# A change to a kernel

A Trainium2 kernel in raw Bass. Each change is traced through the code before it is run; then its result is given, and at the end why.

## The inputs

From the reference program:

~~~python
D_MODEL = 1024
BATCH = 1
SEQ = 256
DEPTH = 2
CHUNK = 64
QBLK = 128
N_ATTN_HEADS = 8
ATTN_HEAD_DIM = 64
N_IDX_HEADS = 8
IDX_HEAD_DIM = 64
TOPK_MAX = 256
N_GLA_HEADS = 4
GLA_HEAD_K = 64
GLA_HEAD_V = 128
GLA_GATE_RANK = 16
GLA_GATE_TAU = 16.0
D_FF = 2816
PLE_DIM = 256
EPS = 1e-6
ATTN_W = N_ATTN_HEADS * ATTN_HEAD_DIM
IDX_Q_W = N_IDX_HEADS * IDX_HEAD_DIM
GLA_K_W = N_GLA_HEADS * GLA_HEAD_K
GLA_V_W = N_GLA_HEADS * GLA_HEAD_V
SPLIT_SIZES = (ATTN_W, ATTN_W, ATTN_W, IDX_Q_W, IDX_HEAD_DIM, N_IDX_HEADS,
               GLA_K_W, GLA_K_W, GLA_V_W, GLA_V_W, GLA_GATE_RANK, D_MODEL, D_MODEL)
W_IN = 5720
kernel_name = "hybrid_dsa_gla_macaron_ple"
_drawn_inputs = setup_inputs
def setup_inputs(seed: int = 0) -> dict:
    key = jax.random.key(seed)
    ks = jax.random.split(key, 24)
    nrm = lambda k, shape, fan: jax.random.normal(k, shape, jnp.float32) * (fan ** -0.5)
    gain = lambda k, shape: 1.0 + 0.01 * jax.random.normal(k, shape, jnp.float32)
    L = DEPTH
    return {
        "x": jax.random.normal(ks[0], (BATCH, SEQ, D_MODEL), jnp.float32),
        "p": jax.random.normal(ks[1], (DEPTH, BATCH, SEQ, PLE_DIM), jnp.float32),
        "w_in": nrm(ks[2], (L, D_MODEL, W_IN), D_MODEL),
        "gla_gate_w2": nrm(ks[3], (L, GLA_GATE_RANK, GLA_K_W), GLA_GATE_RANK),
        "gla_gate_b": 0.1 * jax.random.normal(ks[4], (L, GLA_K_W), jnp.float32),
        "gla_norm": gain(ks[5], (L, GLA_HEAD_V)),
        "w_branch_a": nrm(ks[6], (L, ATTN_W, D_MODEL), ATTN_W),
        "w_branch_b": nrm(ks[7], (L, GLA_V_W, D_MODEL), GLA_V_W),
        "w_out": nrm(ks[8], (L, D_MODEL, D_MODEL), D_MODEL),
        "norm_ff1": gain(ks[9], (L, D_MODEL)),
        "norm_mix": gain(ks[10], (L, D_MODEL)),
        "norm_ff2": gain(ks[11], (L, D_MODEL)),
        "norm_ple": gain(ks[12], (L, D_MODEL)),
        "ff1_w_gate": nrm(ks[13], (L, D_MODEL, D_FF), D_MODEL),
        "ff1_w_up": nrm(ks[14], (L, D_MODEL, D_FF), D_MODEL),
        "ff1_w_down": nrm(ks[15], (L, D_FF, D_MODEL), D_FF),
        "ff2_w_gate": nrm(ks[16], (L, D_MODEL, D_FF), D_MODEL),
        "ff2_w_up": nrm(ks[17], (L, D_MODEL, D_FF), D_MODEL),
        "ff2_w_down": nrm(ks[18], (L, D_FF, D_MODEL), D_FF),
        "ple_w_proj": nrm(ks[19], (L, PLE_DIM, D_MODEL), PLE_DIM),
        "ple_w_gate": nrm(ks[20], (L, D_MODEL, D_MODEL), D_MODEL),
        "norm_final": gain(ks[21], (D_MODEL,)),
    }
def setup_inputs(seed=0):
    import zlib
    import numpy as np
    out = dict(_drawn_inputs(seed))
    spreads = {}
    factors = {'gla_gate_b': 3.043,
     'gla_norm': 8.0,
     'norm_ff1': 4.909,
     'norm_mix': 3.511,
     'norm_ff2': 8.0,
     'norm_ple': 8.0,
     'norm_final': 5.49}
    for name, (base, spread) in spreads.items():
        noise = np.random.default_rng([zlib.crc32(name.encode()), seed]).standard_normal(out[name].shape)
        drawn = base * np.exp(spread * noise) if base else spread * noise
        out[name] = __import__('jax').numpy.asarray(drawn.astype(out[name].dtype))
    for name, factor in factors.items():
        out[name] = (out[name] * factor).astype(out[name].dtype)
    return out
~~~

## The kernel

This version passes the check below. Parts that the changes do not touch are left out, as marked.

~~~python
from contextlib import ExitStack
import numpy as np
import concourse.bass as bass
from concourse import mybir
F32 = mybir.dt.float32
F32R = mybir.dt.float32r
ACT = mybir.ActivationFunctionType
ALU = mybir.AluOpType
AX_X = mybir.AxisListType.X
P = 128
EPS = 1e-6
N_FF = 11
FF1 = 0
MIX = 3 * N_FF
AV, SMALL, IQ, GQ, GK, AQ, AK, GV, GR = MIX, MIX + 2, MIX + 3, MIX + 5, MIX + 6, MIX + 7, MIX + 9, MIX + 11, MIX + 13
MGA, MGB, BRA, BRB, WOUT = MIX + 15, MIX + 19, MIX + 23, MIX + 25, MIX + 27
FF2 = WOUT + 4
PROJ = FF2 + 3 * N_FF
PGATE = PROJ + 1
CHUNKS = PGATE + 4
# ... lines 21 to 26 stand in the diff
LO_PLACE = 128
MOVING_PLACE = 192
BEFORE_HB = 96
TURNS = CHUNKS // SLOTS
assert CHUNKS % SLOTS == 0
# ... lines 32 to 43 left out
BANK_OF = {j: i % MIX_BANKS for i, j in enumerate(JOBS[:JOBS.index("mg0")])}
# ... lines 45 to 51 left out
FILLED_JOBS = [j for j in JOBS if not j.startswith(BY_CHUNK) and j not in ("ya1", "ya3", "yb1", "yb3")]
FILLS = [sum(1 for j in FILLED_JOBS if BANK_OF[j] == b) for b in range(MIX_BANKS)]
FILL_OF = {j: sum(1 for i in FILLED_JOBS[:n + 1] if BANK_OF[i] == BANK_OF[j]) for n, j in enumerate(FILLED_JOBS)}
STEPS = [(qt, r, m) for qt in range(2) for m in range(2) for r in range(2)]
# ... lines 56 to 62 stand in the diff
        def sb(name, shape, dt=F32):
            line = 16
            held = ctx.enter_context(nc.sbuf_tensor(name, [*shape[:-1], -(-shape[-1] // line) * line], dt))
            return held[(slice(None),) * (len(shape) - 1) + (slice(0, shape[-1]),)]
        def sem(name):
            return ctx.enter_context(nc.semaphore(name))
        psum = ctx.enter_context(nc.psum_tensor("psum", [P, 8, 512], F32))
        bank = [psum[:, b, :] for b in range(8)]
        sb("lead", [P, 96])
        x = sb("x", [P, 8, T])
        raw = sb("raw", [P, SLOTS, 2048])
        w_hi = sb("w_hi", [P, SLOTS, 2048], F32R)
        sb("before_w_lo", [P, LO_PLACE // 4])
        w_lo = sb("w_lo", [P, SLOTS, 2048], F32R)
        sb("before_hA", [P, (MOVING_PLACE - LO_PLACE) % 512 // 4])
        hA = [sb(f"hA_{part}", [P, 8, T], F32R) for part in ("hi", "lo")]
# ... lines 79 to 81 left out
        consts = sb("consts", [P, P + 6 * 64 + 512])
        silu = sb("silu", [P, 512])
        hidden = sb("hidden", [P, 2, 512])
        rb = sb("rb", [P, T])
        total = sb("total", [P, T])
        diag = sb("diag", [P, 2, P])
        ones = sb("ones", [P, P])
# ... lines 89 to 91 left out
        gate_sum, gate_act, up_sum, gated_up = (gates[:, 2 * i:2 * i + 2, :] for i in range(4))
# ... lines 93 to 98 left out
        squared = silu[:, :].rearrange("p (c t) -> p c t", t=T)
# ... lines 100 to 103 left out
        gains = sb("gains", [P, 5, 8])
# ... lines 105 to 120 left out
        with ExitStack() as over:
            over.enter_context(nc.sbuf_tensor("before_hB", [P, BEFORE_HB], F32))
            hB = [over.enter_context(nc.sbuf_tensor(f"hB_{part}", [P, 8, T], F32R)) for part in ("hi", "lo")]
            hid = [over.enter_context(nc.sbuf_tensor(f"hid_{part}", [P, 22, T], F32R)) for part in ("hi", "lo")]
        relu = sb("relu", [P, 2, 512])
# ... lines 126 to 141 left out
        qlev = sb("qlev", [P, 512])
        klev = sb("klev", [P, 512])
        qdec = sb("qdec", [P, 512])
        amat = sb("amat", [P, 2, 512])
# ... lines 146 to 151 stand in the diff
        reset = consts[:, P + 6 * 64:P + 6 * 64 + 512]
        def both(t):
            return t.unsqueeze(1).to_broadcast([P, 2, t.shape[-1]])
        def high(pair):
            return psum[:, pair:pair + 2, 0:T]
        landed = [sem(f"landed{s}") for s in range(SLOTS)]
        hi_ready = [sem(f"hi_ready{s}") for s in range(SLOTS)]
        lo_ready = [sem(f"lo_ready{s}") for s in range(SLOTS)]
        chunk_done = [sem(f"chunk_done{s}") for s in range(SLOTS)]
# ... lines 161 to 166 stand in the diff
        layer_landed = sem("layer_landed")
        p_landed = sem("p_landed")
        w2_zeroed = sem("w2_zeroed")
        half_ready = sem("half_ready")
        ones_ready = sem("ones_ready")
        x_done = sem("x_done")
# ... lines 173 to 175 left out
        sq_added = sem("sq_added")
# ... lines 177 to 182 left out
        gate_scaled = sem("gate_scaled")
        silu_done = sem("silu_done")
        up_scaled = sem("up_scaled")
        hidden_done = sem("hidden_done")
        hidden_hi = sem("hidden_hi")
        hidden_lo = sem("hidden_lo")
        acc_ready = sem("acc_ready")
        p_hi = sem("p_hi")
# ... lines 191 to 196 stand in the diff
        tile_hi = sem("tile_hi")
        last_squares = sem("last_squares")
        final_scaled = sem("final_scaled")
        out_ready = sem("out_ready")
# ... lines 201 to 227 left out
        pe_ticks, dve_ticks, pool_ticks, sp_ticks = (sem(f"{e}_ticks") for e in ("pe", "dve", "pool", "sp"))
        START = 1
        def start_counts(eng, sems):
            for s in sems:
                eng.sem_inc(s, START)
        def wait_stands_alone(eng, ticks):
            eng.sem_inc(ticks, 1)
        def turn(L, n, g=0):
            return n % SLOTS, L * TURNS + n // SLOTS + g + 1
        def wait_drained(eng, L, job):
            eng.wait_ge(drained[BANK_OF[job]], L * PER_BANK[BANK_OF[job]] + INDEX_OF[job] + 1 + START)
        def wait_filled(eng, L, job):
            eng.wait_ge(filled[BANK_OF[job]], L * FILLS[BANK_OF[job]] + FILL_OF[job])
        def wait_free(eng, L, job):
            eng.wait_ge(drained[BANK_OF[job]], L * PER_BANK[BANK_OF[job]] + INDEX_OF[job] + START)
        def of_norm(L, k, pair):
            return (L * 4 + k) * 4 + pair
        def piece(i):
            return slice(512 * i, 512 * i + 512)
        block = ctx.enter_context(nc.Block())
        @block.sync
# ... lines 249 to 266 stand in the diff
                sp.dma_start(gnorm[:, :], a["gla_norm"][L].rearrange("(o n) -> o n", o=1).to_broadcast([P, P])
                             ).then_inc(layer_landed, 16)
                for n in range(SLOTS, CHUNKS if last else CHUNKS + SLOTS):
                    chunk(L, n)
                    if n == FF2 + 8:
                        sp.wait_ge(hidden_lo, L * 22 + 12)
                        wait_stands_alone(sp, sp_ticks)
                        sp.dma_start(p_in, a["p"][L]).then_inc(p_landed, 16)
            for i in range(4):
# ... lines 276 to 287 stand in the diff
                sp.wait_ge(out_ready, i + 1)
                sp.dma_start(out[:, 2 * i:2 * i + 2, :], final[:, 2 * i:2 * i + 2, :]).then_inc(stored, 16)
            sp.wait_ge(stored, 64)
        @block.tensor
        def _(pe):
            def operands(L, n, g=0):
                s, t = turn(L, n, g)
                pe.wait_ge(lo_ready[s], t + START)
                return s
# ... lines 297 to 300 left out
            def by_columns(s, o, h):
                wh, wl = (w[:, s, :].rearrange("p (k n) -> p k n", n=256) for w in (w_hi, w_lo))
                for c in range(2):
                    for k in range(8):
                        mm = three(o[:, c * T:(c + 1) * T], wh[:, k, c * P:(c + 1) * P], wl[:, k, c * P:(c + 1) * P],
                                   h[0][:, k, :], h[1][:, k, :], k == 0, k == 7)
                mm.then_inc(chunk_done[s], 1)
            def pairs(s, first, h, c, ks):
                wh, wl = (w[:, s, :].rearrange("p (k n) -> p k n", n=256) for w in (w_hi, w_lo))
                for k in ks:
                    mm = three(bank[first + c][:, 0:T], wh[:, k, c * P:(c + 1) * P], wl[:, k, c * P:(c + 1) * P],
                               h[0][:, k, :], h[1][:, k, :], k == 0, k == 7)
                return mm
            def by_pairs(s, first, h):
                pairs(s, first, h, 0, range(8))
                pairs(s, first, h, 1, range(8)).then_inc(chunk_done[s], 1)
            def by_tokens(s, o, h, ks, first, last, ahead=None):
# ... lines 318 to 324 left out
                return mm.then_inc(chunk_done[s], 1)
            def token_sums(L, k, b):
                pe.wait_ge(sq_added, of_norm(L, k, 4) + START)
                for t in range(2):
                    mm = pe.matmul(bank[b][:, T + t:T + t + 1], total[:, t * P:(t + 1) * P], ones[:, 0:1], start=True, stop=True)
                mm.then_inc(sums_done, 1)
            def spread(L, k, b):
                pe.wait_ge(diag_done, L * 4 + k + 1)
                pe.matmul(bank[b][:, 0:T], ones[:, :], diag[:, :, :].rearrange("p a t -> p (a t)"), start=True, stop=True
                          ).then_inc(rb_sum, 1)
            def ffn(L, off, f, h):
                F = L * 22 + f * 11
                k = 2 * f
                s = operands(L, off) if f else turn(L, off)[0]
                for m in range(4):
                    if f == 0 and m < 3:
                        pe.wait_ge(piece_lo, L * 3 + m + 1)
                    elif f == 0:
                        operands(L, off)
                    pe.wait_ge(h_ready, of_norm(L, k, m + 1))
# ... lines 345 to 362 stand in the diff
                    for u in range(8):
                        m, k = divmod(8 * c + u, 22)
                        if m == 0 and k == 0:
                            pe.wait_ge(hidden_lo, F + 10)
                            pe.wait_ge(rb_ready, L * 4 + 2 * f + 1)
                        if m == 0 and k == 20:
                            pe.wait_ge(hidden_lo, F + 11)
                        if m >= 2 and k == 0:
                            pe.wait_ge(x_done, L * 16 + 8 * f + m - 1)
                        for i in range(2):
                            mm = three(bank[DOWN_BANKS[m] + i][:, 0:T], wh[:, u, i * P:(i + 1) * P], wl[:, u, i * P:(i + 1) * P],
# ... lines 374 to 376 left out
                    mm.then_inc(chunk_done[s], 1)
            def mix(L):
# ... lines 379 to 399 left out
                def tiles_ready(k):
                    if k % 2 == 0:
                        pe.wait_ge(h_ready, of_norm(L, 1, k // 2 + 1))
                av = lambda t: bank[BANK_OF[f"av{t}"]]
                by_tokens(operands(L, AV), av, hA, range(0, 4), True, False, tiles_ready)
                token_sums(L, 1, 6)
                by_tokens(operands(L, AV + 1), av, hA, range(4, 8), False, True, tiles_ready)
                spread(L, 1, 6)
                chunk(SMALL, "small")
                chunk(IQ, "iq0")
                chunk(IQ + 1, "iq1")
                wait_drained(pe, L, "small")
                wait_free(pe, L, "wi")
                pe.wait_ge(const_landed, 32)
                for t in range(2):
                    mm = pe.transpose(bank[BANK_OF["wi"]][:, t * P:(t + 1) * P], ikT[:, 1, t * P:(t + 1) * P], ident)
                done(mm, "wi")
                for j in range(0, 8, 2):
                    if j < 4:
                        wait_drained(pe, L, f"iq{j // 2}")
# ... lines 420 to 422 left out
                pe.wait_ge(layer_landed, (L + 1) * 64)
                wait_free(pe, L, "glog")
                for c in range(2):
                    mm = pe.matmul(bank[BANK_OF["glog"]][:, c * T:(c + 1) * T], w2[:, c * P:(c + 1) * P], ikT[0:24, 1, :],
# ... lines 427 to 519 left out
                def gla_out(t):
# ... lines 521 to 529 left out
                    for pair in range(2):
                        for c in chunks:
                            at = (2 * pair + t) * P + 64 * (c % 2)
# ... lines 533 to 578 left out
                for i in range(4):
# ... lines 580 to 584 left out
                    if i == 0:
# ... lines 586 to 589 left out
                        mm.then_inc(chunk_done[s], 1)
                        continue
                    if i == 3:
                        pe.wait_ge(x_done, L * 16 + 5)
                    by_pairs(s, first, hB)
            def embed(L):
                s = operands(L, PROJ)
                pe.wait_ge(p_lo, L + 1)
                wh, wl = (w[:, s, :].rearrange("p (k n) -> p k n", n=1024) for w in (w_hi, w_lo))
                for m in range(8):
                    for k in range(2):
                        mm = three(bank[m // 2][:, (m % 2) * T:(m % 2 + 1) * T], wh[:, k, m * P:(m + 1) * P], wl[:, k, m * P:(m + 1) * P],
                                   pT_hi_[:, k, :], pT_lo_[:, k, :], k == 0, k == 1)
                mm.then_inc(chunk_done[s], 1)
                token_sums(L, 3, 7)
                for i in range(4):
                    s = operands(L, PGATE + i)
                    if i == 0:
# ... lines 608 to 631 stand in the diff
        def _(act):
            steps = [0]
            def step(L, ins):
                ins.then_inc(scalar_step, 1)
                steps[0] += 1
                act.wait_ge(scalar_step, L * SCALAR_STEPS + steps[0])
            def split(L, n, g=0):
                s, t = turn(L, n, g)
                act.wait_ge(landed[s], t * 16)
                act.wait_ge(chunk_done[s], t - 1 + START)
                act.activation(w_hi[:, s, :], raw[:, s, :], ACT.Copy).then_inc(hi_ready[s], 1)
            def chunk_products(L, n, g=0):
                s, t = turn(L, n, g)
                act.wait_ge(chunk_done[s], t + START)
            def take_pair(L, k, m, h):
                if k:
                    act.wait_ge(x_done, L * 16 + 4 * (k - 1) + m + 1)
                if k == 1 and m == 0:
                    act.wait_ge(layer_landed, (L + 1) * 64)
                for c in (2 * m, 2 * m + 1):
                    dst = final[:, c, :] if h is None else h[0][:, c, :]
                    ins = act.activation(dst, x[:, c, :], ACT.Copy, scale=gains[:, k, c:c + 1])
                ins.then_inc(h_hi_ready, 1)
                act.wait_ge(sq_added, of_norm(L, k, m) + START)
                act.activation(squared[:, :, :], x[:, 2 * m:2 * m + 2, :], ACT.Square).then_inc(sq_done, 1)
            def split_pieces(L, n):
                s, t = turn(L, n)
                act.wait_ge(landed[s], t * 16)
                act.wait_ge(chunk_done[s], t - 1 + START)
                for i in range(4):
                    act.activation(w_hi[:, s, piece(i)], raw[:, s, piece(i)], ACT.Copy).then_inc(piece_hi if i < 3 else hi_ready[s], 1)
            def take_rb(L, k, b):
                act.wait_ge(rb_sum, L * 4 + k + 1)
                act.activation(rb[:, :], bank[b][:, 0:T], ACT.Copy).then_inc(rb_ready, 1)
            def ffn(L, off, f, k, h):
                F = L * 22 + f * 11
# ... lines 668 to 689 left out
            def mix(L):
# ... lines 691 to 742 left out
                def exps(j):
# ... lines 744 to 747 left out
                    for i in range(2):
                        ins = act.activation(prob[:, j % 2, i * nk:(i + 1) * nk], relu[:, j % 2, i * nk:(i + 1) * nk], ACT.Exp,
# ... lines 750 to 788 left out
                for q in range(4):
# ... lines 790 to 793 left out
                    for pair in range(2):
                        h = 2 * pair + hh
                        ins = act.activation(go[:, t, h * P:(h + 1) * P], bank[BANK_OF[f"go{q}"]][:, pair * P:(pair + 1) * P],
                                             ACT.Square, accum_out=gss[:, 4 * t + h:4 * t + h + 1])
                    ins.then_inc(gss_done, 1)
                for t in range(2):
                    wait_filled(act, L, f"gT{t}")
                    act.activation(obT_hi[:, :, t * P:(t + 1) * P], bank[BANK_OF[f"gT{t}"]][:, :].rearrange("p (h t) -> p h t", h=4),
                                   ACT.Copy).then_inc(gT_hi_ready, 1)
# ... lines 803 to 805 left out
                for i in range(4):
                    act.wait_ge(merged, L * 4 + i + 1)
                    act.activation(hB[0][:, 2 * i:2 * i + 2, :], gate_b[:, 2 * i:2 * i + 2, :], ACT.Copy).then_inc(merged_hi, 1)
# ... lines 809 to 815 left out
            def embed(L, last):
                split(L, PROJ + 3)
                take_rb(L, 3, 7)
                for i in range(3):
                    n = PGATE + i
                    act.wait_ge(pgate_scaled, L * 4 + i + 1)
                    act.activation(gate_act, gate_sum, ACT.Tanh, scale=0.5).then_inc(pgate_tanh, 1)
                    if n + 3 == CHUNKS and not last:
                        split_pieces(L, n + 3)
                    elif n + 3 < CHUNKS or not last:
                        split(L, n + 3)
                    take_pair(L, 4, i, None if last else hB)
# ... lines 828 to 848 stand in the diff
                mix(L)
                ffn(L, FF2, 1, 3, hA)
                embed(L, last)
                assert steps[0] == SCALAR_STEPS, steps
                steps[0] = 0
            act.wait_ge(half_ready, 1)
            act.activation(rsum[:, 0, :], half_neg[:, 0:2], ACT.Copy)
            act.wait_ge(gain_landed, 16)
            def first_squares(m):
                act.wait_ge(sq_added, of_norm(0, 0, m) + START)
                act.activation(squared[:, :, :], x[:, 2 * m:2 * m + 2, :], ACT.Square).then_inc(sq_done, 1)
            for m in range(4):
                act.wait_ge(x_landed[m], 16)
                for c in (2 * m, 2 * m + 1):
                    ins = act.activation(hB[0][:, c, :], x[:, c, :], ACT.Copy, scale=gains[:, 0, c:c + 1])
                ins.then_inc(h_hi_ready, 1)
                act.wait_ge(piece_landed[m] if m < 3 else landed[0], 16)
# ... lines 866 to 875 stand in the diff
        def _(pool):
            steps = [0]
            def step(L, ins):
                ins.then_inc(pool_step, 1)
                steps[0] += 1
                pool.wait_ge(pool_step, L * POOL_STEPS + steps[0])
            def root(L, out_, done):
                pool.tensor_tensor(out_, out_, half_neg[:, 0:out_.shape[1]], ALU.pow).then_inc(done, 1)
            def norm(L, k, pairs=4):
                for m in range(pairs):
                    pool.wait_ge(sq_done, of_norm(L, k, m + 1))
                    if m == 0:
                        pool.tensor_tensor(total[:, :], squared[:, 0, :], squared[:, 1, :], ALU.add).then_inc(sq_added, 1)
                    else:
                        pool.wait_ge(sq_added, of_norm(L, k, m) + START)
                        step(L, pool.tensor_tensor(total[:, :], total[:, :], squared[:, 0, :], ALU.add))
                        pool.tensor_tensor(total[:, :], total[:, :], squared[:, 1, :], ALU.add).then_inc(sq_added, 1)
# ... lines 893 to 896 left out
            pool.memset(ones[:, :], 1.0).then_inc(ones_ready, 1)
# ... lines 898 to 901 left out
            def layer(L, last):
# ... lines 903 to 905 left out
                pool.tensor_tensor(klev[:, :], gkT[:, :], lev[:, :], ALU.mult).then_inc(lev_ready, 1)
                pool.tensor_tensor(qdec[:, :], gqT[:, :], qdec[:, :], ALU.mult).then_inc(lev_ready, 1)
                for j in range(7):
                    if j < 6:
# ... lines 910 to 912 left out
                        pool.tensor_tensor(qlev[:, :], gqT[:, :], lev[:, :], ALU.mult).then_inc(lev_ready, 1)
                    if j:
                        for hh in range(2):
# ... lines 916 to 918 left out
                            at = amat[:, hh, :].rearrange("p (n w) -> p n w", w=1 << j)[:, :, 1 << j - 1:1 << j]
                            pool.tensor_tensor(at, at, masked[:, hh, 0:256].rearrange("p (n w) -> p n w", w=1 << j - 1), ALU.add
                                               ).then_inc(masked_added, 1)
                for t in range(2):
# ... lines 923 to 925 left out
                    step(L, pool.tensor_scalar(gr, gss[:, 4 * t:4 * t + 4], 1.0 / P, EPS, ALU.mult, ALU.add))
                    root(L, gr, grstd_done)
                norm(L, 2)
                norm(L, 3)
# ... lines 930 to 936 stand in the diff
        def _(dve):
            steps = [0]
            def step(L, ins):
                ins.then_inc(vector_step, 1)
                steps[0] += 1
                dve.wait_ge(vector_step, L * VECTOR_STEPS + steps[0])
            def split(L, n, g=0):
                s, t = turn(L, n, g)
                dve.wait_ge(hi_ready[s], t)
                dve.tensor_tensor(w_lo[:, s, :], raw[:, s, :], w_hi[:, s, :].bitcast(F32), ALU.subtract).then_inc(lo_ready[s], 1)
            def chunk_products(L, n, g=0):
                s, t = turn(L, n, g)
                dve.wait_ge(chunk_done[s], t + START)
            def split_pieces(L, n):
                s, t = turn(L, n)
                for i in range(4):
                    if i < 3:
                        dve.wait_ge(piece_hi, (L + 1) * 3 + i + 1)
                    else:
                        dve.wait_ge(hi_ready[s], t)
                    dve.tensor_tensor(w_lo[:, s, piece(i)], raw[:, s, piece(i)], w_hi[:, s, piece(i)].bitcast(F32), ALU.subtract
                                      ).then_inc(piece_lo if i < 3 else lo_ready[s], 1)
            def rest_pair(L, k, m, h):
                dve.wait_ge(h_hi_ready, of_norm(L, k, m + 1))
                for c in (2 * m, 2 * m + 1):
                    ins = dve.scalar_tensor_tensor(out=h[1][:, c, :], in0=x[:, c, :], scalar=gains[:, k, c:c + 1],
                                                   in1=h[0][:, c, :].bitcast(F32), op0=ALU.mult, op1=ALU.subtract)
                ins.then_inc(h_ready, 1)
            def add_half(L, m, first):
                xs = x[:, 2 * m:2 * m + 2, :]
                dve.scalar_tensor_tensor(out=xs, in0=high(first), scalar=0.5, in1=xs, op0=ALU.mult, op1=ALU.add
                                         ).then_inc(x_done, 1)
            def mean_square(L, k, b):
                dve.wait_ge(sums_done, L * 4 + k + 1)
                dve.tensor_scalar(mean[:, :], bank[b][:, T:T + 2], 1.0 / D, EPS, ALU.mult, ALU.add).then_inc(mean_done, 1)
# ... lines 972 to 977 stand in the diff
                    n = off + 2 * g
                    if g == 0:
# ... lines 980 to 990 stand in the diff
                    split(L, n + 4)
                    dve.wait_ge(hidden_hi, F + g + 1)
                    dve.tensor_tensor(hid[1][:, 2 * g:2 * g + 2, :], gated_up, hid[0][:, 2 * g:2 * g + 2, :].bitcast(F32),
                                      ALU.subtract).then_inc(hidden_lo, 1)
                for c in range(N_FF):
                    n = off + DOWN + c
# ... lines 997 to 1007 left out
                    if f == 1 and c == 0:
                        dve.wait_ge(p_hi, L + 1)
                        dve.tensor_tensor(small_lo[:, 2, :], p_in, small_hi[:, 2, :].bitcast(F32), ALU.subtract).then_inc(p_lo, 1)
            def tiles(b):
                return bank[b].rearrange("p (c t) -> p c t", t=T)
            def two_tiles(job):
                return tiles(BANK_OF[job])
            def take(L, job, dst):
                dve.tensor_tensor(dst, two_tiles(job), both(rb), ALU.mult).then_inc(drained[BANK_OF[job]], 1)
            def top_k(L, qt, halfway=None):
                nk = P * (qt + 1)
                sc = score[:, qt, 0:nk]
                step(L, dve.memset(score[0:64, qt, nk - 64:nk], INADMISSIBLE))
                for eight in range(8):
                    if eight == 4 and halfway is not None:
                        halfway()
                    wait_stands_alone(dve, dve_ticks)
                    step(L, dve.max(top8[:, :], sc))
                    wait_stands_alone(dve, dve_ticks)
                    step(L, dve.match_replace(sc, top8[:, :], sc, REPLACED))
                dve.tensor_scalar(selbias[:, qt, 0:nk], sc, -3.0e38, FAR, ALU.is_ge, ALU.mult).then_inc(selected, 1)
            def mix(L):
                dve.wait_ge(const_landed, 32)
                split(L, MIX + 3)
                dve.wait_ge(rstd_done, L * 4 + 2)
                for r, factor in ((r_eighth, 0.125), (r_less, -0.125), (r_half, 0.5)):
                    dve.tensor_scalar(r[:, :], rstd[:, :], factor, None, ALU.mult)
                split(L, MIX + 4)
                dve.wait_ge(rb_ready, L * 4 + 2)
                chunk_products(L, SMALL)
# ... lines 1038 to 1042 left out
                for j in range(8):
# ... lines 1044 to 1046 left out
                    for i in range(2):
# ... lines 1048 to 1050 left out
                        if j % 4 == 0 and i == 0:
                            ins = dve.tensor_scalar(sc, rl, wi[:, qt, h:h + 1], None, ALU.mult)
                        else:
                            ins = dve.scalar_tensor_tensor(out=sc, in0=rl, scalar=wi[:, qt, h:h + 1], in1=sc,
# ... lines 1055 to 1057 left out
                        else:
                            ins.then_inc(scores_added, 1)
# ... lines 1060 to 1062 left out
                dve.scalar_tensor_tensor(out=gqT[:, :].rearrange("p (c t) -> p c t", t=T), in0=two_tiles(name), scalar=0.125, in1=both(rb),
                                         op0=ALU.mult, op1=ALU.mult).then_inc(drained[BANK_OF[name]], 1)
# ... lines 1065 to 1072 left out
                dve.tensor_tensor_scan(bcum[:, :], reset, dist[:, :], 0.0, ALU.mult, ALU.add).then_inc(gla_scan, 1)
# ... lines 1074 to 1106 left out
                def normalise(j):
# ... lines 1108 to 1110 left out
                    for i in range(2):
                        pr = prob[:, j % 2, i * nk:(i + 1) * nk]
                        ins = dve.tensor_scalar(pr, pr, rsum[:, j % 2, i:i + 1], None, ALU.mult)
# ... lines 1114 to 1134 left out
                for c, u, job in [(1, u1, "U1"), (2, u0[:, 1, :, :], "U0")]:
                    for pair in range(2):
                        ins = dve.scalar_tensor_tensor(out=state[:, c, pair, :], in0=state[:, c - 1, pair, :],
# ... lines 1138 to 1141 left out
                def rest_oa(n):
                    qt, _, m = STEPS[2 * n]
                    dve.wait_ge(oa_hi_ready, L * 4 + n + 1)
                    at = (slice(0, P), slice(2 * m, 2 * m + 2), slice(qt * P, (qt + 1) * P))
# ... lines 1146 to 1183 left out
                for t in range(2):
                    dve.wait_ge(grstd_done, L * 2 + t + 1)
                    for hh in range(2):
                        name = f"go{2 * t + hh}"
                        for pair in range(2):
                            h = 2 * pair + hh
                            ins = dve.scalar_tensor_tensor(out=go[:, t, h * P:(h + 1) * P],
# ... lines 1191 to 1218 left out
                for i in range(4):
# ... lines 1220 to 1222 left out
                    dve.tensor_tensor(flat_(gb), flat_(ga), flat_(gb), ALU.add).then_inc(merged, 1)
                    if i == 1:
                        split(L, WOUT + 1)
                    if i % 2:
                        for u in (i - 1, i):
                            dve.wait_ge(merged_hi, L * 4 + u + 1)
                            dve.tensor_tensor(hB[1][:, 2 * u:2 * u + 2, :], gate_b[:, 2 * u:2 * u + 2, :],
                                              hB[0][:, 2 * u:2 * u + 2, :].bitcast(F32), ALU.subtract).then_inc(merged_lo, 1)
# ... lines 1231 to 1239 left out
            def embed(L, last):
                split(L, PROJ + 3)
                dve.wait_ge(rb_ready, L * 4 + 4)
                for i in range(3):
                    n = PGATE + i
                    chunk_products(L, n)
                    dve.tensor_tensor(gate_sum, tiles(4 + i), both(rb), ALU.mult).then_inc(pgate_scaled, 1)
                    if i and not last:
                        rest_pair(L, 4, i - 1, hB)
                    dve.wait_ge(pgate_tanh, L * 4 + i + 1)
                    step(L, dve.scalar_tensor_tensor(out=gate_act, in0=gate_act, scalar=1.0, in1=tiles(i), op0=ALU.add, op1=ALU.mult))
                    xs = x[:, 2 * i:2 * i + 2, :]
                    dve.scalar_tensor_tensor(out=xs, in0=gate_act, scalar=0.5, in1=xs, op0=ALU.mult, op1=ALU.add).then_inc(x_done, 1)
                    if n + 3 == CHUNKS and not last:
# ... lines 1254 to 1271 stand in the diff
                if not last:
                    for c in range(2):
                        dve.wait_ge(h_hi_ready if c else tile_hi, of_norm(L, 4, 4) if c else (L + 1))
                        ins = dve.scalar_tensor_tensor(out=hB[1][:, 6 + c, :], in0=x[:, 6 + c, :], scalar=gains[:, 4, 6 + c:7 + c],
                                                       in1=hB[0][:, 6 + c, :].bitcast(F32), op0=ALU.mult, op1=ALU.subtract)
                    ins.then_inc(h_ready, 1)
                mean_square(L, 4, 4)
                if not last:
                    split(L, PGATE + 6)
            start_counts(dve, lo_ready)
            def layer(L, last):
                ffn(L, FF1, 0, 1, hA)
                mix(L)
                ffn(L, FF2, 1, 3, hA)
                embed(L, last)
                assert steps[0] == VECTOR_STEPS, steps
                steps[0] = 0
            dve.wait_ge(gain_landed, 16)
            for m in range(4):
                dve.wait_ge(x_landed[m], 16)
                rest_pair(0, 0, m, hB)
                if m < 3:
                    dve.wait_ge(piece_hi, m + 1)
                else:
# ... lines 1296 to 1306 stand in the diff
            dve.wait_ge(h_hi_ready, of_norm(L_N, 0, 3))
            dve.wait_ge(final_scaled, 2)
            for i in range(4):
                dve.tensor_tensor(final[:, 2 * i:2 * i + 2, :], final[:, 2 * i:2 * i + 2, :], both(bank[4][:, 0:T]), ALU.mult
# ... lines 1311 to 1369 left out
~~~

## The check

Each version is built for the chip and then run in the instruction-level simulator with its race detector on. The run must end, and the outputs must be finite and agree with the reference within bounds. A version can fail by a data race, a semaphore race, a deadlock, NaN or inf, wrong values, a read of memory that it has not written, or a refusal by the build. The simulator fills memory that was never written with NaN and refuses most reads of bytes that still belong to an earlier tile. The race detector takes semaphore waits and drains, with what follows from them, as order. Queue order serves between TensorE's matmuls and transposes, except in the row-tile case below; on another engine it does not order a compute instruction's write after an earlier compute instruction's read, whatever the distance. It also counts as data races, when nothing orders them, two engines on one PSUM bank and 32-partition quadrant, reads included; two matmuls from different row tiles of one tiling mode into one bank and quadrant; and two Pool instructions in which different Q7 cores both read or both write the same 16 partitions, the cores being counted from each operand's start partition. A wait on an engine's compute instruction covers its earlier compute instructions. Most reads of SBUF or PSUM bytes last written under another tensor's name are refused, padding included.

## Change 1, to the kernel above

~~~diff
--- before.py
+++ after.py
@@ -21,6 +21,8 @@
 DOWN = 2 * N_FF
 WOUT_BANKS = (6, 0, 2, 6)
 DOWN_BANKS = (4, 6, 4, 6)
+LAST_TILES = (5, 7)
+UP_BANKS = (6, 7, 0, 1, 2, 3)
 SLOTS = 3
 T = 256
 D = 1024
@@ -56,7 +58,7 @@
 REPLACED = -3.3e38
 INADMISSIBLE = -2.9e38
 FAR = -1e30
-VECTOR_STEPS, SCALAR_STEPS, POOL_STEPS = 64, 8, 14
+VECTOR_STEPS, SCALAR_STEPS, POOL_STEPS = 65, 8, 14
 def hybrid_trunk(nc, a, out):
     L_N = a["gla_gate_w2"].shape[0]
     with ExitStack() as ctx:
@@ -146,6 +148,7 @@
         state = sb("state", [P, 3, 2, P])
         p_in = relu[:, 0, :]
         final = gates[:, 8:16, :]
+        last_squared = relu[:, 1, :].rearrange("p (c t) -> p c t", t=T)
         lev = ikT[:, :, :].rearrange("p a t -> p (a t)")
         go = iqT[:, :, :].rearrange("p a t -> p (a t)").rearrange("p (a t) -> p a t", a=2)
         ident = consts[:, 0:P]
@@ -161,6 +164,8 @@
         piece_landed = [sem(f"piece_landed{i}") for i in range(3)]
         piece_hi = sem("piece_hi")
         piece_lo = sem("piece_lo")
+        next_hi = sem("next_hi")
+        next_lo = sem("next_lo")
         const_landed = sem("const_landed")
         gain_landed = sem("gain_landed")
         x_landed = [sem(f"x_landed{i}") for i in range(4)]
@@ -191,6 +196,7 @@
         p_lo = sem("p_lo")
         pgate_scaled = sem("pgate_scaled")
         pgate_tanh = sem("pgate_tanh")
+        tile_ready = sem("tile_ready")
         tile_scaled = sem("tile_scaled")
         tile_tanh = sem("tile_tanh")
         tile_added = sem("tile_added")
@@ -249,18 +255,16 @@
         def _(sp):
             def chunk(L, n):
                 s, t = turn(L, n)
-                if not (isinstance(L, int) and L == 0 and n < SLOTS):
+                if L or n >= SLOTS:
                     sp.wait_ge(lo_ready[s], t - 1 + START)
                     wait_stands_alone(sp, sp_ticks)
                 at = L * CHUNKS + n
-                src = a["weights"][at] if isinstance(at, int) else a["weights"][bass.ds(at, 1)].rearrange("o p n -> p (o n)")
-                sp.dma_start(raw[:, s, :], src).then_inc(landed[s], 16)
+                sp.dma_start(raw[:, s, :], a["weights"][at]).then_inc(landed[s], 16)
             def layer(L, last):
                 sp.wait_ge(h_ready, of_norm(L, 0, 4))
                 sp.wait_ge(w2_zeroed, 1)
                 wait_stands_alone(sp, sp_ticks)
-                sp.dma_start(gains[:, 1:5, :], a["gains"][L, :, 1:5, :] if isinstance(L, int) else
-                             a["gains"][bass.ds(L, 1), :, 1:5, :].rearrange("o p k m -> p (o k) m")).then_inc(layer_landed, 16)
+                sp.dma_start(gains[:, 1:5, :], a["gains"][L, :, 1:5, :]).then_inc(layer_landed, 16)
                 sp.dma_start(w2[GA_ROW:GA_ROW + 16, :], a["gla_gate_w2"][L]).then_inc(layer_landed, 16)
                 sp.dma_start(gbias[:, :], a["gla_gate_b"][L].rearrange("(c p) -> p c", p=P),
                              allow_slow_non_contiguous=True).then_inc(layer_landed, 16)
@@ -276,12 +280,11 @@
                 sp.dma_start(x[:, 2 * i:2 * i + 2, :], a["x"][:, 2 * i:2 * i + 2, :]).then_inc(x_landed[i], 16)
                 if i == 0:
                     sp.dma_start(gains[:, 0, :], a["gains"][0, :, 0, :]).then_inc(gain_landed, 16)
-                sp.dma_start(raw[:, 0, piece(i)], a["weights"][0, :, piece(i)]).then_inc(piece_landed[i] if i < 3 else landed[0], 16)
-            sp.dma_start(ident, a["consts"][:, 0:P]).then_inc(const_landed, 16)
             chunk(0, 1)
             chunk(0, 2)
+            sp.dma_start(ident, a["consts"][:, 0:P]).then_inc(const_landed, 16)
             sp.dma_start(consts[:, P:], a["consts"][:, P:]).then_inc(const_landed, 16)
-            with sp.Fori(0, L_N - 1) as L:
+            for L in range(L_N - 1):
                 layer(L, False)
             layer(L_N - 1, True)
             for i in range(4):
@@ -345,18 +348,29 @@
                     for c in range(2):
                         mm = pairs(s, 0, h, c, (2 * m, 2 * m + 1))
                 mm.then_inc(chunk_done[s], 1)
-                token_sums(L, k, 4)
-                s = operands(L, off + 1)
-                pairs(s, 2, h, 0, range(8))
-                spread(L, k, 4)
-                pairs(s, 2, h, 1, range(8)).then_inc(chunk_done[s], 1)
-                for g in range(1, N_FF):
-                    s = operands(L, off + 2 * g)
-                    pe.wait_ge(gate_scaled, F + g)
-                    by_pairs(s, 0, h)
-                    s = operands(L, off + 2 * g + 1)
-                    pe.wait_ge(up_scaled, F + g)
-                    by_pairs(s, 2, h)
+                s = turn(L, off + 1)[0] if L == 0 and f == 0 else operands(L, off + 1)
+                for m in range(4):
+                    if m == 2:
+                        token_sums(L, k, 4)
+                    if L == 0 and f == 0:
+                        if m < 3:
+                            pe.wait_ge(next_lo, m + 1)
+                        else:
+                            operands(L, off + 1)
+                    for c in range(2):
+                        mm = pairs(s, 2, h, c, (2 * m, 2 * m + 1))
+                mm.then_inc(chunk_done[s], 1)
+                for q in range(2, 2 * N_FF):
+                    s = operands(L, off + q)
+                    if q in (4, 5):
+                        pe.wait_ge(gate_scaled, F + 1)
+                    elif q in (6, 7):
+                        pe.wait_ge(up_scaled, F + 1)
+                    elif q >= 8:
+                        pe.wait_ge(up_scaled if q % 2 else gate_scaled, F + q // 2 - 2)
+                    if q == 2:
+                        spread(L, k, 4)
+                    by_columns(s, bank[UP_BANKS[(q - 2) % 6]], h)
                 for c in range(N_FF):
                     s = operands(L, off + DOWN + c)
                     wh, wl = (w[:, s, :].rearrange("p (u n) -> p u n", n=256) for w in (w_hi, w_lo))
@@ -608,24 +622,29 @@
                         pe.wait_ge(h_ready, of_norm(L, 3, 4))
                     if i == 3:
                         pe.wait_ge(rb_ready, L * 4 + 4)
-                    by_columns(s, bank[4 + i], hA)
+                    if i < 3:
+                        by_columns(s, bank[4 + i], hA)
+                    else:
+                        pe.wait_ge(pgate_scaled, L * 4 + 2)
+                        pairs(s, LAST_TILES[0], hA, 0, range(8)).then_inc(tile_ready, 1)
+                        pairs(s, LAST_TILES[1] - 1, hA, 1, range(8)).then_inc(chunk_done[s], 1)
                     if i == 0:
                         spread(L, 3, 7)
             start_counts(pe, chunk_done)
             pe.wait_ge(ones_ready, 1)
-            with pe.Fori(0, L_N) as L:
+            for L in range(L_N):
                 ffn(L, FF1, 0, hB)
                 mix(L)
                 ffn(L, FF2, 1, hA)
                 embed(L)
             pe.wait_ge(sq_added, of_norm(L_N, 0, 3) + START)
-            for t in range(2):
-                half = slice(t * P, (t + 1) * P)
-                pe.matmul(bank[4][:, T + t:T + t + 1], total[:, half], ones[:, 0:1], start=True, stop=False)
-                for c in range(2):
-                    if t == 0:
-                        pe.wait_ge(last_squares, c + 1)
-                    mm = pe.matmul(bank[4][:, T + t:T + t + 1], squared[:, c, half], ones[:, 0:1], start=False, stop=c == 1)
+            for c in range(3):
+                if c:
+                    pe.wait_ge(last_squares, c)
+                for t in range(2):
+                    half = slice(t * P, (t + 1) * P)
+                    mm = pe.matmul(bank[4][:, T + t:T + t + 1], last_squared[:, c - 1, half] if c else total[:, half], ones[:, 0:1],
+                                   start=c == 0 and t == 0, stop=c == 2, skip_group_check=True)
             mm.then_inc(sums_done, 1)
             spread(L_N, 0, 4)
         @block.scalar
@@ -828,21 +847,19 @@
                 for c in range(2):
                     act.wait_ge(pgate_scaled if c else tile_scaled, (L * 4 + 4) if c else (L + 1))
                     act.activation(gate_act[:, c, :], gate_sum[:, c, :], ACT.Tanh, scale=0.5).then_inc(pgate_tanh if c else tile_tanh, 1)
-                if last:
-                    act.wait_ge(sq_added, of_norm(L, 4, 3) + START)
-                    for c in range(2):
-                        act.wait_ge(x_done if c else tile_added, (L * 16 + 16) if c else (L + 1))
-                        act.activation(squared[:, c, :], x[:, 6 + c, :], ACT.Square).then_inc(last_squares, 1)
-                    for c in range(2):
+                    act.wait_ge(x_done if c else tile_added, (L * 16 + 16) if c else (L + 1))
+                    if last:
+                        act.activation(last_squared[:, c, :], x[:, 6 + c, :], ACT.Square).then_inc(last_squares, 1)
                         act.activation(final[:, 6 + c, :], x[:, 6 + c, :], ACT.Copy, scale=gains[:, 4, 6 + c:7 + c]).then_inc(final_scaled, 1)
-                else:
-                    for c in range(2):
-                        act.wait_ge(x_done if c else tile_added, (L * 16 + 16) if c else (L + 1))
+                    else:
                         act.activation(hB[0][:, 6 + c, :], x[:, 6 + c, :], ACT.Copy, scale=gains[:, 4, 6 + c:7 + c]
                                        ).then_inc(h_hi_ready if c else tile_hi, 1)
+                if not last:
                     act.wait_ge(sq_added, of_norm(L, 4, 3) + START)
                     act.activation(squared[:, :, :], x[:, 6:8, :], ACT.Square).then_inc(sq_done, 1)
                     split(L, PGATE + 6)
+            for i in range(4):
+                act.dma_start(raw[:, 0, piece(i)], a["weights"][0, :, piece(i)]).then_inc(piece_landed[i] if i < 3 else landed[0], 16)
             start_counts(act, drained)
             def layer(L, last):
                 ffn(L, FF1, 0, 1, hA)
@@ -866,10 +883,13 @@
                 act.activation(w_hi[:, 0, piece(m)], raw[:, 0, piece(m)], ACT.Copy).then_inc(piece_hi if m < 3 else hi_ready[0], 1)
                 if m:
                     first_squares(m - 1)
-            first_squares(3)
-            split(0, 1)
+            act.wait_ge(landed[1], 16)
+            for i in range(4):
+                act.activation(w_hi[:, 1, piece(i)], raw[:, 1, piece(i)], ACT.Copy).then_inc(next_hi if i < 3 else hi_ready[1], 1)
+                if i == 0:
+                    first_squares(3)
             split(0, 2)
-            with act.Fori(0, L_N - 1) as L:
+            for L in range(L_N - 1):
                 layer(L, False)
             layer(L_N - 1, True)
         @block.gpsimd
@@ -930,7 +950,7 @@
                 norm(L, 4, 3 if last else 4)
                 assert steps[0] == POOL_STEPS + before - last, steps
                 steps[0] = before
-            with pool.Fori(0, L_N - 1) as L:
+            for L in range(L_N - 1):
                 layer(L, False)
             layer(L_N - 1, True)
         @block.vector
@@ -972,6 +992,8 @@
                 dve.wait_ge(rstd_done, L * 4 + k + 1)
                 dve.tensor_tensor(diag[:, :, :], both(ident), rstd[:, :].unsqueeze(2).to_broadcast([P, 2, P]), ALU.mult
                                   ).then_inc(diag_done, 1)
+            def products(q):
+                return high(2 * q) if q < 2 else tiles(UP_BANKS[(q - 2) % 6])
             def ffn(L, off, f, k, h):
                 F = L * 22 + f * 11
                 for g in range(N_FF):
@@ -980,11 +1002,11 @@
                         split(L, n + 3)
                         dve.wait_ge(rb_ready, L * 4 + 2 * f + 1)
                     chunk_products(L, n)
-                    dve.tensor_tensor(gate_sum, high(0), both(rb), ALU.mult).then_inc(gate_scaled, 1)
+                    dve.tensor_tensor(gate_sum, products(2 * g), both(rb), ALU.mult).then_inc(gate_scaled, 1)
                     if g:
                         split(L, n + 3)
                     chunk_products(L, n + 1)
-                    dve.tensor_tensor(up_sum, high(2), both(rb), ALU.mult).then_inc(up_scaled, 1)
+                    dve.tensor_tensor(up_sum, products(2 * g + 1), both(rb), ALU.mult).then_inc(up_scaled, 1)
                     dve.wait_ge(up_scaled, F + g + 1)
                     dve.wait_ge(silu_done, F + g + 1)
                     dve.tensor_tensor(gated_up, up_sum, gate_act, ALU.mult).then_inc(hidden_done, 1)
@@ -1254,18 +1276,18 @@
                         split_pieces(L, n + 3)
                     elif n + 3 < CHUNKS or not last:
                         split(L, n + 3)
-                chunk_products(L, PGATE + 3)
                 for c in range(2):
-                    dve.tensor_tensor(gate_sum[:, c, :], tiles(7)[:, c, :], rb[:, :], ALU.mult).then_inc(pgate_scaled if c else tile_scaled, 1)
-                if not last:
-                    rest_pair(L, 4, 2, hB)
-                for c in range(2):
+                    if c:
+                        chunk_products(L, PGATE + 3)
+                    else:
+                        dve.wait_ge(tile_ready, L + 1)
+                    dve.tensor_tensor(gate_sum[:, c, :], bank[LAST_TILES[c]][:, 0:T], rb[:, :], ALU.mult
+                                      ).then_inc(pgate_scaled if c else tile_scaled, 1)
+                    if c == 0 and not last:
+                        rest_pair(L, 4, 2, hB)
                     dve.wait_ge(pgate_tanh if c else tile_tanh, (L * 4 + 4) if c else (L + 1))
                     g = gate_act[:, c, :]
-                    ins = dve.scalar_tensor_tensor(out=g, in0=g, scalar=1.0, in1=tiles(3)[:, c, :], op0=ALU.add, op1=ALU.mult)
-                    if c:
-                        step(L, ins)
-                for c in range(2):
+                    step(L, dve.scalar_tensor_tensor(out=g, in0=g, scalar=1.0, in1=tiles(3)[:, c, :], op0=ALU.add, op1=ALU.mult))
                     xs = x[:, 6 + c, :]
                     dve.scalar_tensor_tensor(out=xs, in0=gate_act[:, c, :], scalar=0.5, in1=xs, op0=ALU.mult, op1=ALU.add
                                              ).then_inc(x_done if c else tile_added, 1)
@@ -1296,11 +1318,17 @@
                     dve.wait_ge(hi_ready[0], 1)
                 dve.tensor_tensor(w_lo[:, 0, piece(m)], raw[:, 0, piece(m)], w_hi[:, 0, piece(m)].bitcast(F32), ALU.subtract
                                   ).then_inc(piece_lo if m < 3 else lo_ready[0], 1)
-            split(0, 1)
+            for i in range(4):
+                if i < 3:
+                    dve.wait_ge(next_hi, i + 1)
+                else:
+                    dve.wait_ge(hi_ready[1], 1)
+                dve.tensor_tensor(w_lo[:, 1, piece(i)], raw[:, 1, piece(i)], w_hi[:, 1, piece(i)].bitcast(F32), ALU.subtract
+                                  ).then_inc(next_lo if i < 3 else lo_ready[1], 1)
+            split(0, 2)
             dve.wait_ge(const_landed, 16)
             mean_square(0, 0, 4)
-            split(0, 2)
-            with dve.Fori(0, L_N - 1) as L:
+            for L in range(L_N - 1):
                 layer(L, False)
             layer(L_N - 1, True)
             dve.wait_ge(rb_sum, L_N * 4 + 1)
~~~

### Trace

1. Hunks in order.
 - Constants: `LAST_TILES = (5, 7)` and `UP_BANKS = (6, 7, 0, 1, 2, 3)`; `VECTOR_STEPS` 64 to 65.
 - New view `last_squared` on `relu[:, 1, :]`; new semaphores `next_hi`, `next_lo`, `tile_ready`.
 - SP: integer layer indices; the four pieces of chunk 0 leave SP; `ident` is loaded after chunks 1 and 2.
 - PE `ffn`: up product 0 by k-pairs in banks 2, 3; `token_sums` inside it; `spread` before q=2; q=2..21 by columns over six banks.
 - PE `embed`: last gate in banks 5 and 7. PE final sums: one group over two columns of bank 4.
 - ACT: tail order, `last_squared`, weight-piece DMAs, chunk 1 split in pieces.
 - DVE: `products(q)`, tail order, chunk 1 in pieces, `split(0, 2)` before `mean_square`.
 - All `Fori` loops become Python loops.

2. Unrolling. PE, SP, ACT, Pool and DVE visit layers 0 and 1. `if L or n >= SLOTS` skips the wait only for L=0, n<3, as before. The step counts use `L * VECTOR_STEPS + steps[0]`. The DVE tail used to call `step` once (`if c:`) and now calls it for both c, so 64+1=65. This agrees with the constant.

3. Start-up weights. ACT issues four DMAs into `raw[:, 0, piece(i)]`, and the last raises `landed[0]`. Can SP's chunk 3 mix its increments with this? Chunk 3 has slot 0, t=2, and waits `lo_ready[0]` at 2. DVE gives that only after `hi_ready[0]`, which ACT gives after waiting `landed[0]` at 16. The increments are ordered.

4. `const_landed`. DVE waits for 16 while two SP DMAs raise it by 16 each. The Trainium skill (DMA page) warns that two DMAs in flight on one semaphore can fill each other's counts. Does the move create that? Before, ident and the remaining constants were also issued without a wait between them, and chunks 1 and 2 in between raise other semaphores. The ordering relation between the two increments is unaltered; the smaller distance makes an overlap likelier on silicon. It stays as a residual risk.

5. Chunk 1 in pieces. ACT waits `landed[1]` at 16, raises `next_hi` to 3, then `hi_ready[1]` to 1. DVE waits 1, 2, 3, then `hi_ready[1]`, and raises `next_lo` to 3 and `lo_ready[1]` to 2. PE at m=3 calls `operands(0, 1)`, which waits 2. Piece i holds 512 elements, which is k=2i, 2i+1 of width 256, exactly the pairs PE reads. `first_squares(3)` needs `sq_added` for three pairs, given by Pool without any need of chunk 1.

6. The moved `token_sums` and `spread`: is there a cycle? In layer 0 DVE splits chunk 2 before `mean_square`, and ACT splits it independently. PE gives `sums_done` at q=1, m=2, needing only chunks 0 and 1. For layer 1, DVE splits chunk 103 (`PGATE + 5`) in the i=2 trip, then runs `mean_square(L, 4, 4)`, then `split(L, PGATE + 6)`. PE's token sums need at most chunk 103; its spread needs chunk 104, split before DVE waits `rb_ready`. ACT too splits `PGATE + 6` before entering `ffn`. For FF2 the mix tails are left out. The shared `ffn` begins on DVE with `split(L, n + 3)`, so chunks up to off+2 are split by then; whether FF2+1 precedes `mean_square` there is not visible.

7. Banks in `ffn`. q=0 uses banks 0, 1 and q=1 uses 2, 3. Then q=2 is bank 6, q=3 bank 7, q=4 bank 0, q=5 bank 1, q=6 bank 2, q=7 bank 3, q=8 bank 6.
 - q=4, 5 wait `gate_scaled` F+1, the read of banks 0 and 1. q=6, 7 wait `up_scaled` F+1, the read of banks 2 and 3.
 - q=8 waits `gate_scaled` F+2, the read of q=2; q=9 waits `up_scaled` F+2, the read of q=3. q=14 waits `gate_scaled` F+5, the read of q=8 (g=4).
 - q=20 is `UP_BANKS[0]`=6 and waits F+8, the read of q=14 (g=7). q=21 is bank 7 and waits `up_scaled` F+8.
 - `products(q)` uses the same indices, and `tiles` is defined before it is called. Both forms give [P, 2, 256].
 PE reaches q only after products through about q-4, so DVE's splits through 2g+4 stay ahead and no wait loops back.

8. Down product. m=1 writes banks 6 and 7, which q=20 and 21 now also use. Flattened step 20 waits `hidden_lo` F+11 and comes before step 22, where m=1 begins. DVE's last reads precede that increment. Bank 4 is protected by `rb_ready` at m=0.

9. Entry into `ffn`. For layer 1, PE writes banks 0 and 1 after `piece_lo` 4, raised by `split_pieces` after DVE has read `tiles(1)`. Banks 2, 3, 6 and 7 follow `h_ready` for all four pairs, whose last increment follows the DVE reads of banks 3, 5 and 7. For FF2, WOUT's last reads of banks 6 and 7 precede the x pairs behind the same wait.

10. By-column accumulation. Column tile c=0 finishes k=0..7 before c=1's start clears the bank's bits, so no partial sum is lost. For q=1 each of banks 2 and 3 has its own group, and `token_sums` goes to bank 4.

11. Embed's last gate. Bank 5 was read in trip i=1, and PE waits `pgate_scaled` at `L * 4 + 2`, exactly that read. `LAST_TILES[1] - 1` plus c=1 gives bank 7; ACT's rb read is covered by `rb_ready` 4. DVE reads bank 5 after `tile_ready` L+1 while PE writes bank 7, different banks. Bank 7 is read after `chunk_done`.

12. Tail handshake. c=0: `tile_scaled`, tanh, `tile_tanh`, update, `tile_added`, ACT copy. c=1 uses `pgate_scaled` 4, `pgate_tanh` 4, `x_done` 16. DVE never waits on ACT's copy before raising c=1's inputs, so there is no cycle. `rest_pair(L, 4, 2, hB)` waits on ACT's `take_pair`, which lies ahead of tanh c=0 and needs only `x_done` 15 and Pool. Each `step` orders the `gate_act` write before its read.

13. `last_squared`. Suspicion: relu is allocated after `over` closes and may share bytes with `hB_hi`. Relu's second half would lie over early `hB_hi` tiles. In the last layer `take_pair` gets None, so nothing writes hB after WOUT, whose PE reads precede `x_done`. Relu's earlier readers in mix are covered through `x_done`. `p_in` is the other half. ACT writes both 256-wide parts under relu's name before PE reads them behind `last_squares` 1 and 2.

14. Final sums. c=0, t=0 starts, clearing all bits of bank 4; column T+1 then has a clear bit and is overwritten at t=1. The four later matmuls accumulate, and nothing starts again. This holds by the Trainium skill's PSUM page: without `first_mm`, clear bits overwrite and set bits add. Dropping ACT's `sq_added` wait is harmless because `squared` is no longer overwritten.

15. No fault follows from the printed lines. The riskiest new access is PE's write of banks 6 and 7 in both up and down phases; `pe.wait_ge(hidden_lo, F + 11)` closes it. The residual risks are the unseen mix tail and `const_landed`. The forecast is a pass.

Verdict before the run: it passes the check (chance of passing: 86 in 100).

### Result

The version failed with a semaphore race.

~~~text
SemaphoreRace: DVE (I-13018) waits for semaphore $119 const_landed >= 16, which can be met by SP (I-59) (incremented it to 16) and also by SP (I-60) (incremented it to 32): on hardware the wait may pass after either.
~~~

## Trying a fix

Step 4 names this fault: DVE's `const_landed` wait for 16 can be met by I-59, `ident`, or I-60, the remaining constants, which the change now issues back to back. Nothing orders I-60 after the wait or I-59. The repair counts both increments, so DVE waits for 32.

~~~diff
--- before.py
+++ after.py
@@ -1327,5 +1327,5 @@
                                   ).then_inc(next_lo if i < 3 else lo_ready[1], 1)
             split(0, 2)
-            dve.wait_ge(const_landed, 16)
+            dve.wait_ge(const_landed, 32)
             mean_square(0, 0, 4)
             for L in range(L_N - 1):
~~~

With 32 the wait counts both increments, and the printed code gives `const_landed` no third one. SP issues both constant loads without waiting for DVE, so no cycle arises, and the waits for 32 in the mix stay valid. No semaphore, byte or step count changes. The remaining risk is a second fault hidden behind this one, in the new bank order, the tail or the left-out lines. Chance of passing: 85 in 100.

The patched version passed the check.

The run confirms that counting both constant loads clears the race and that the check finds no second fault behind it; the patched version was not run on a chip. The patch cures the fault but adds more order than needed: `mean_square(0, 0, 4)` reads `ident` alone, yet now waits for the remaining constants too, so their landing can no longer overlap it. A semaphore of its own for either load would keep that overlap.

## Why change 1 failed

The deciding rule is in the message and in the Trainium skill's DMA page: DMAs in flight on one semaphore can fill each other's counts, and completion is not FIFO. Unless the waiting engine already knows that the counted increments landed, a DMA's increment that a wait does not count is safe only when it is ordered after the wait or after the increments counted.

In the passing kernel nothing printed ordered the second constant load after the wait or after `ident` either, but DVE already knew that `ident` had landed when it waited. SP issued `ident` before chunk 1 on the same queue, and DVE's `split(0, 1)`, which follows `landed[1]` at 16, stood before the wait: each DMA engine's increment lands after its earlier writes, so chunk 1's full count showed `ident` landed. In the changed kernel a chip can read `ident` before it has all landed (not run).

The trace in hindsight. Step 4 went wrong in its conclusion. It named the pair and the rule, and it found the two increments as unordered with each other as before, but it ended with "It stays as a residual risk". It took an unordered pair that had passed once as one that would pass again.

The step named DVE's wait for 16, but of the issuing side it weighed only what lies between the two loads, not that `ident` now comes after chunks 1 and 2. Step 6 recorded that "DVE splits chunk 2 before `mean_square`" but never brought it back to the wait: with `ident` issued after chunk 2, that split does not show `ident` landed.

Step 15's "No fault follows from the printed lines" is false for the same reason. Steps 2, 6 and 7 hold in their numbers: 65 vector steps, chunks 103 and 104, and the bank rotation with waits at F+8. The run of the patched version agrees with them.

To carry over. When a change moves a DMA or a wait, list every increment of the waited semaphore: if a DMA's increment that the wait does not count is ordered neither after the wait nor after the increments that it counts, and the waiting engine does not already know that those landed, count it as a semaphore race even where an earlier version passed.
